# A change to a kernel

A Trainium2 kernel in Tile. Each change is traced through the code before it is run; then its result is given, and at the end why.

## The inputs

From the reference program:

~~~python
D_MODEL = 2048
BATCH = 1
SEQ = 256
DEPTH = 1
Q_BLOCK = 128
ROPE_THETA = 10000.0
NORM_EPS = 1e-6
MLA_HEADS = 8
MLA_NOPE_DIM = 128
MLA_ROPE_DIM = 64
MLA_V_DIM = 128
MLA_Q_LORA = 512
MLA_KV_LORA = 256
MLA_OUT = MLA_HEADS * MLA_V_DIM
DIFF_HEADS = 4
DIFF_HEAD_DIM = 128
DIFF_V_DIM = 2 * DIFF_HEAD_DIM
DIFF_W = DIFF_HEADS * 2 * DIFF_HEAD_DIM
DIFF_OUT = DIFF_HEADS * DIFF_V_DIM
MIX_WIDTH = MLA_OUT + DIFF_OUT
IN_SPLITS = (MLA_Q_LORA, MLA_KV_LORA, MLA_ROPE_DIM, DIFF_W, DIFF_W, DIFF_W)
IN_WIDTH = sum(IN_SPLITS)
MEM_TOKENS = 256
X_HEADS = 4
X_HEAD_DIM = 128
X_WIDTH = X_HEADS * X_HEAD_DIM
FFN_HIDDEN = int(math.ceil(8 * D_MODEL / 3 / 256) * 256)
kernel_name = "hybrid_mla_diffattn_parallel_heads_encoder"
_drawn_inputs = setup_inputs
def setup_inputs(seed: int = 0) -> dict:
    key = jax.random.key(seed)
    ks = iter(jax.random.split(key, 40))
    def dense(shape):
        return jax.random.normal(next(ks), shape, jnp.float32) * (shape[-2] ** -0.5)
    def gain(n):
        return 1.0 + 0.02 * jax.random.normal(next(ks), (DEPTH, n), jnp.float32)
    x = jax.random.normal(next(ks), (BATCH, SEQ, D_MODEL), jnp.float32)
    mem = jax.random.normal(next(ks), (BATCH, MEM_TOKENS, D_MODEL), jnp.float32)
    offsets = jax.random.randint(next(ks), (BATCH, 1), 0, 1024, dtype=jnp.int32)
    positions = jnp.arange(SEQ, dtype=jnp.int32)[None, :] + offsets
    return {
        "x": x,
        "mem": mem,
        "positions": positions,
        "g_mix": gain(D_MODEL),
        "w_in": dense((DEPTH, D_MODEL, IN_WIDTH)),
        "g_q_lat": gain(MLA_Q_LORA),
        "w_uq": dense((DEPTH, MLA_Q_LORA, MLA_HEADS * (MLA_NOPE_DIM + MLA_ROPE_DIM))),
        "g_kv_lat": gain(MLA_KV_LORA),
        "w_ukv": dense((DEPTH, MLA_KV_LORA, MLA_HEADS * (MLA_NOPE_DIM + MLA_V_DIM))),
        "lambda_q1": 0.1 * jax.random.normal(next(ks), (DEPTH, DIFF_HEAD_DIM), jnp.float32),
        "lambda_k1": 0.1 * jax.random.normal(next(ks), (DEPTH, DIFF_HEAD_DIM), jnp.float32),
        "lambda_q2": 0.1 * jax.random.normal(next(ks), (DEPTH, DIFF_HEAD_DIM), jnp.float32),
        "lambda_k2": 0.1 * jax.random.normal(next(ks), (DEPTH, DIFF_HEAD_DIM), jnp.float32),
        "g_diff_sub": gain(DIFF_V_DIM),
        "w_out": dense((DEPTH, MIX_WIDTH, D_MODEL)),
        "g_xattn": gain(D_MODEL),
        "g_mem": gain(D_MODEL),
        "w_xq": dense((DEPTH, D_MODEL, X_WIDTH)),
        "w_xk": dense((DEPTH, D_MODEL, X_WIDTH)),
        "w_xv": dense((DEPTH, D_MODEL, X_WIDTH)),
        "w_xo": dense((DEPTH, X_WIDTH, D_MODEL)),
        "g_ffn": gain(D_MODEL),
        "w_gate": dense((DEPTH, D_MODEL, FFN_HIDDEN)),
        "w_up": dense((DEPTH, D_MODEL, FFN_HIDDEN)),
        "w_down": dense((DEPTH, FFN_HIDDEN, D_MODEL)),
        "g_final": 1.0 + 0.02 * jax.random.normal(next(ks), (D_MODEL,), jnp.float32),
    }
def setup_inputs(seed=0):
    import zlib
    import numpy as np
    out = dict(_drawn_inputs(seed))
    spreads = {}
    factors = {'g_mix': 2.87,
     'g_q_lat': 8.0,
     'g_kv_lat': 8.0,
     'lambda_q1': 2.891,
     'g_diff_sub': 4.916,
     'g_xattn': 8.0,
     'g_mem': 8.0,
     'g_ffn': 4.186,
     'g_final': 2.716}
    for name, (base, spread) in spreads.items():
        noise = np.random.default_rng([zlib.crc32(name.encode()), seed]).standard_normal(out[name].shape)
        drawn = base * np.exp(spread * noise) if base else spread * noise
        out[name] = __import__('jax').numpy.asarray(drawn.astype(out[name].dtype))
    for name, factor in factors.items():
        out[name] = (out[name] * factor).astype(out[name].dtype)
    return out
~~~

## The kernel

This version passes the check below. Parts that the changes do not touch are left out, as marked.

~~~python
import math
from contextlib import ExitStack
import numpy as np
import concourse.bass as bass
import concourse.tile as tile
from concourse import mybir
from concourse.masks import make_identity
from concourse._compat import with_exitstack
F32 = mybir.dt.float32
F32R = mybir.dt.float32r
BF16 = mybir.dt.bfloat16
I32 = mybir.dt.int32
AF = mybir.ActivationFunctionType
ALU = mybir.AluOpType
AX = mybir.AxisListType
P = 128
S = 256
NT = S // P
D = 2048
KT = D // P
NH = 8
DN = 128
DR = 64
QL = 512
KVL = 256
DH = 4
DD = 128
DV = 256
XH = 4
XD = 128
FF = 5632
NFC = FF // 512
NPC = (FF - 512) // 1024
GU_KINDS = "PPWPWPPP"
DN_KINDS = "PP" + "PPPW" * NPC
PLAIN, SUMS = ((0, 0), (0, 1), (1, 0), (1, 1)), ((0, 1), (0, 0), (1, 1), (1, 0))
EPS = 1e-6
LAMBDA_INIT = 0.8 - 0.6 * math.exp(-0.3 * 0)
RMAGIC = 12582912.0
class Split:
    def __init__(self, h, l):
        self.h, self.l = h, l
    def __getitem__(self, idx):
        return Split(self.h[idx], self.l[idx])
def turn_constants(n=5):
    from fractions import Fraction
    pi = Fraction(314159265358979323846264338327950288419716939937510582097494459, 10**62)
    left = 1 / (2 * pi)
    parts = []
    for _ in range(n):
        e = math.floor(math.log2(abs(float(left))))
        q = Fraction(2) ** (e - 11)
        v = round(left / q) * q
        parts.append(float(v))
        left -= v
    return parts
@with_exitstack
def encoder_block(ctx: ExitStack, tc: tile.TileContext, a, out):
    nc = tc.nc
    PS = bass.MemoryType.PSUM
    const = ctx.enter_context(tc.tile_pool(name="const", bufs=1))
    wp = ctx.enter_context(tc.tile_pool(name="wp", bufs=3))
    act = ctx.enter_context(tc.tile_pool(name="act", bufs=24))
    sb = ctx.enter_context(tc.tile_pool(name="sb", bufs=2))
    small = ctx.enter_context(tc.tile_pool(name="small", bufs=4))
    pacc = ctx.enter_context(tc.tile_pool(name="pacc", bufs=4, space=PS))
    pps = ctx.enter_context(tc.tile_pool(name="pps", bufs=4, space=PS))
    tables = ExitStack()
    tp = tables.enter_context(tc.tile_pool(name="tp", bufs=1))
    def mm(o, l, r, start, stop):
        nc.tensor.matmul(o, l.h, r.h, start=start, stop=False)
        nc.tensor.matmul(o, l.h, r.l, start=False, stop=False)
        nc.tensor.matmul(o, l.l, r.h, start=False, stop=stop)
    last_split, last_cast = [None], [None]
    def split_into(dst, src, scale=None):
        if scale is None:
            last_cast[0] = nc.scalar.copy(out=dst.h, in_=src).ins
            last_split[0] = nc.vector.tensor_tensor(out=dst.l, in0=src, in1=dst.h.bitcast(F32), op=ALU.subtract).ins
        else:
            nc.scalar.activation(dst.h, src, AF.Copy, scale=scale)
            nc.vector.scalar_tensor_tensor(
                out=dst.l, in0=src, scalar=scale, in1=dst.h.bitcast(F32), op0=ALU.mult, op1=ALU.subtract
            )
    def act_tile(shape=(P, 4, S), name="act"):
        return Split(
            act.tile(list(shape), F32R, name=name + "_h", tag="act"),
            act.tile(list(shape), F32R, name=name + "_l", tag="act"),
        )
    def weights(src, fine=False, pool=None, before_k=None, cut=None, raw=None):
        nk, ncols = src.shape[1:]
        begun = raw is not None
        if not begun:
            raw = wp.tile([P, 2048], F32, name="wraw", tag="wraw", bufs=3)
        raw = raw[:, :nk * ncols].rearrange("p (k c) -> p k c", k=nk)
        step = 1 if fine else nk
        for k in range(0, nk, step):
            if before_k is not None:
                before_k(k)
            if begun and k == 0:
                continue
            tc.keep_in_program_order(nc.sync.dma_start(out=raw[:, k:k + step, :], in_=src[:, k:k + step, :]))
        ks = []
        step = max(1, 1024 // ncols // 2 * 2)
        for k in range(0, nk, step):
            n = min(step, nk - k)
            if pool:
                w = pool((P, n, ncols), "w")
            else:
                w = [wp.tile([P, 1024], F32R, name=x, tag=x, bufs=4)[:, :n * ncols].rearrange("p (k c) -> p k c", k=n)
                     for x in ("wh", "wl")]
                w = Split(*w)
            if fine:
                for j in range(n):
                    for c in ([slice(0, ncols)] if cut is None or k + j else [slice(0, cut), slice(cut, ncols)]):
                        split_into(w[:, j, c], raw[:, k + j, c])
            else:
                split_into(w, raw[:, k:k + n, :])
            ks += [w[:, j, :] for j in range(n)]
        return ks
    def project(actT, pieces, before=None, fine=0):
        accs = [pacc.tile([P, 512], F32, name="acc", tag="acc") for _ in range(NT)]
        ncols = pieces[0].shape[2]
        nk = sum(src.shape[1] for src in pieces)
        kt = 0
        for i, src in enumerate(pieces):
            if before is not None:
                before(i)
            for w in weights(src, i < fine):
                x = actT(kt)
                for tt in range(NT):
                    mm(accs[tt][:, :ncols], x[tt] if isinstance(x, tuple) else x[:, tt * P:(tt + 1) * P], w,
                       start=kt == 0, stop=kt == nk - 1)
                kt += 1
        return accs
    def nat(name):
        return sb.tile([P, 512], F32, name=name, tag="nat", bufs=7)
    def ps_tile(name):
        return pps.tile([P, 512], F32, name=name, tag="ps")
    def rstd_of(ms, eps, name):
        cols = ms.shape[-1]
        r = small.tile([P, cols], F32, name=name, tag=name, bufs=2)
        nc.vector.tensor_scalar(out=r, in0=ms, scalar1=eps, scalar2=None, op0=ALU.add)
        nc.gpsimd.tensor_tensor(out=r, in0=r, in1=mhalf[:, :cols], op=ALU.pow)
        return r
    def meansq(src, dst, cols, n):
        junk = sb.tile([P, 512], BF16, name="junk", tag="junk", bufs=1)
        nc.scalar.activation(junk[:, :cols], src, AF.Square, scale=n ** -0.5, accum_out=dst)
    LAT = KVL + DR
    lat_raw = wp.tile([P, 2048], F32, name="wraw", tag="wraw", bufs=3)
    for c0, c1 in ((0, QL), (QL, QL + LAT)):
        tc.keep_in_program_order(nc.scalar.dma_start(out=lat_raw[:, c0:c1], in_=a["w_in_lat"][0, :, 0, c0:c1]))
    warm = nat("warm")[:, :256]
    nc.vector.memset(warm, 0.0)
    first = small.tile([P, 1], F32, name="first", bufs=1)
    nc.scalar.copy(out=first, in_=warm[:, :1])
    warm = warm.bitcast(BF16)
    wps = pps.tile([P, 512], F32, name="wps", tag="ps")
    for _ in range(8):
        nc.tensor.matmul(wps, warm[:, :P], warm, start=True, stop=True)
    gains = const.tile([P, 74], F32, name="gains")
    g_mix, g_q, g_kv = gains[:, 0:16], gains[:, 16:20], gains[:, 20:22]
    g_x, g_m, g_f = gains[:, 22:38], gains[:, 38:54], gains[:, 54:70]
    NF = DR // 2 + DD // 2
    posi = const.tile([P, NT], I32, name="posi")
    invf = const.tile([P, NF], F32, name="invf")
    ident = const.tile([P, P], F32, name="ident")
    make_identity(nc, ident)
    mhalf = const.tile([P, 8], F32, name="mhalf")
    nc.gpsimd.memset(mhalf, -0.5)
    class Transposed:
        def __init__(self, src, g, name, first=None):
            self.src, self.g, self.name, self.pieces, self.first = src, g, name, [], first
        def load(self, i, k=0, n=4):
            if k == 0:
                self.pieces.append(act_tile(name=self.name))
            t = self.pieces[i]
            raw = act.tile([P, 4, S], F32, name="xraw", tag="act")
            tc.keep_in_program_order(nc.sync.dma_start(out=raw[:, :n, :], in_=self.src[i, :, k:k + n, :]))
            if i == k == 0 and self.first is not None:
                self.first()
            for j in range(n):
                kt = 4 * i + k + j
                split_into(t[:, k + j, :], raw[:, j, :], self.g[:, kt:kt + 1])
        def load_one(self, k):
            self.load(0, k, 1)
        def __call__(self, kt):
            return self.pieces[kt // 4][:, kt % 4, :]
    x_res = [const.tile([P, D], F32, name=f"xres{tt}") for tt in range(NT)]
    xss = small.tile([P, NT, 4], F32, name="xss", tag="xss", bufs=1)
    x0T = Transposed(a["xT"], g_mix, "x0T",
                     lambda: tc.keep_in_program_order(nc.sync.dma_start(out=gains, in_=a["gains"])))
    w_in = a["w_in"]
    acc_q = [pacc.tile([P, 512], F32, name="acc", tag="acc") for _ in range(NT)]
    acc_kv = [ps_tile("acckv") for _ in range(NT)]
    for i in range(8):
        if i == 1:
            x0T.load(0, 2, 2)
        elif i and i % 2 == 0:
            x0T.load(i // 2)
        if i == 3:
            tc.keep_in_program_order(nc.sync.dma_start(out=posi, in_=a["pos"]))
            tc.keep_in_program_order(nc.sync.dma_start(out=invf, in_=a["invf"].partition_broadcast(P)))
        if i >= 6:
            tc.keep_in_program_order(
                nc.sync.dma_start(out=x_res[i - 6], in_=a["x"][(i - 6) * P:(i - 5) * P, :]))
        for k, w in enumerate(weights(a["w_in_lat"][i], i == 0, before_k=x0T.load_one if i == 0 else None,
                                      cut=QL if i == 0 else None, raw=lat_raw if i == 0 else None)):
            xk = x0T(2 * i + k)
            for tt in range(NT):
                x = xk[:, tt * P:(tt + 1) * P]
                mm(acc_q[tt], x, w[:, :QL], i + k == 0, i == 7 and k == 1)
                mm(acc_kv[tt][:, :LAT], x, w[:, QL:], i + k == 0, i == 7 and k == 1)
    posf = const.tile([P, NT], F32, name="posf")
    nc.gpsimd.tensor_copy(out=posf, in_=posi)
    ang = tp.tile([P, NT, NF], F32, name="ang")
    for tt in range(NT):
        nc.gpsimd.tensor_scalar(out=ang[:, tt, :], in0=invf, scalar1=posf[:, tt:tt + 1], scalar2=None, op0=ALU.mult)
    a1r = tp.tile([P, NT, NF], F32R, name="a1r")
    nc.gpsimd.tensor_copy(out=a1r, in_=ang)
    a1 = a1r.bitcast(F32)
    a2 = tp.tile([P, NT, NF], F32, name="a2")
    nc.gpsimd.tensor_tensor(out=a2, in0=ang, in1=a1, op=ALU.subtract)
    turns = tp.tile([P, NT, NF], F32, name="turns")
    prod = tp.tile([P, NT, NF], F32, name="prod")
    def less_whole(dst, src):
        nc.gpsimd.tensor_scalar(out=ang, in0=src, scalar1=RMAGIC, scalar2=-RMAGIC, op0=ALU.add, op1=ALU.add)
        nc.gpsimd.tensor_tensor(out=dst, in0=src, in1=ang, op=ALU.subtract)
    cs = turn_constants()
    terms = [(a1, cs[4]), (a2, cs[3]), (a1, cs[3]), (a2, cs[2]), (a1, cs[2]), (a2, cs[1]), (a1, cs[1]), (a2, cs[0]),
             (a1, cs[0])]
    for n, (part, c) in enumerate(terms):
        dst = turns if n == 0 else prod
        nc.gpsimd.tensor_scalar(out=dst, in0=part, scalar1=c, scalar2=None, op0=ALU.mult)
        if n >= 4:
            less_whole(prod, prod)
        if n:
            nc.gpsimd.tensor_tensor(out=turns, in0=turns, in1=prod, op=ALU.add)
    less_whole(turns, turns)
    nc.gpsimd.tensor_scalar(out=prod, in0=turns, scalar1=0.25, scalar2=None, op0=ALU.add)
    less_whole(prod, prod)
    def rope(dst, src, c_t, s_t, heads, half):
        n = heads * 2 * half
        sv = src.rearrange("p (g t f) -> p g t f", g=heads, t=2)
        dv = dst.rearrange("p (g t f) -> p g t f", g=heads, t=2)
        tmp = nat("ropetmp")
        tv = tmp[:, :n].rearrange("p (g t f) -> p g t f", g=heads, t=2)
        for h in range(2):
            nc.vector.tensor_tensor(out=tv[:, :, h, :], in0=sv[:, :, 1 - h, :],
                                    in1=s_t[:, h, :].unsqueeze(1).to_broadcast([P, heads, half]), op=ALU.mult)
            nc.vector.tensor_tensor(out=dv[:, :, h, :], in0=sv[:, :, h, :],
                                    in1=c_t[:, h, :].unsqueeze(1).to_broadcast([P, heads, half]), op=ALU.mult)
        nc.vector.tensor_tensor(out=dst, in0=dst, in1=tmp[:, :n], op=ALU.add)
    def transposed(dst, src, tt, n, gain=None, raw=None):
        pt = ps_tile("pt")
        for j in range(n):
            nc.tensor.transpose(out=pt[:, j * P:(j + 1) * P], in_=src[:, j * P:(j + 1) * P], identity=ident)
        pv = pt[:, :n * P].rearrange("p (j t) -> p j t", t=P)
        if gain is not None:
            g = nat("gT").rearrange("p (j t) -> p j t", t=P) if raw is None else raw[:, :, tt * P:(tt + 1) * P]
            nc.vector.tensor_tensor(out=g[:, :n, :], in0=pv, in1=gain.unsqueeze(2).to_broadcast([P, n, P]),
                                    op=ALU.mult)
            pv = g[:, :n, :]
        split_into(dst[:, :n, tt * P:(tt + 1) * P], pv)
    def rms_rows(c, src, tt, width, n, name):
        nc.vector.tensor_scalar(out=c[:, :width], in0=src[:, :width], scalar1=rstd1[:, tt:tt + 1], scalar2=None,
                                op0=ALU.mult)
        ss = small.tile([P, 1], F32, name="ss", tag="ss")
        meansq(c[:, :n], ss, n, n)
        r = rstd_of(ss, EPS, name)
        nc.vector.tensor_scalar(out=c[:, :n], in0=c[:, :n], scalar1=r, scalar2=None, op0=ALU.mult)
    def diff_project(half, which):
        return project(x0T, [w_in[2 * which + half, i] for i in range(4)])
# ... lines 273 to 275 left out
    for tt in range(NT):
        for c in range(4):
            meansq(x_res[tt][:, c * 512:(c + 1) * 512], xss[:, tt, c:c + 1], 512, D)
    xs1 = small.tile([P, NT], F32, name="xs1", tag="xs1", bufs=1)
    nc.vector.reduce_sum(out=xs1, in_=xss, axis=AX.X)
    rstd1 = rstd_of(xs1, EPS, "rstd1")
    two_pi = float(np.nextafter(np.float32(2 * math.pi), np.float32(0)))
    cosr = const.tile([P, NT, 2, DR // 2], F32, name="cosr")
    sinr = const.tile([P, NT, 2, DR // 2], F32, name="sinr")
    cosd = const.tile([P, NT, 2, DD // 2], F32, name="cosd")
    sind = const.tile([P, NT, 2, DD // 2], F32, name="sind")
    def latents_normalized():
        cqs = [nat("cq") for _ in range(NT)]
        for tt in range(NT):
            rms_rows(cqs[tt], acc_q[tt], tt, QL, QL, "rq")
        with tc.issue_after(last_cast[0]):
            for c_t, s_t, f0, f1 in ((cosr, sinr, 0, DR // 2), (cosd, sind, DR // 2, NF)):
                for h in range(2):
                    nc.scalar.activation(s_t[:, :, h, :], turns[:, :, f0:f1], AF.Sin, scale=two_pi if h else -two_pi)
                    nc.scalar.activation(c_t[:, :, h, :], prod[:, :, f0:f1], AF.Sin, scale=two_pi)
        for t in (cosd, sind):
            for tt in range(NT):
                nc.gpsimd.tensor_scalar(out=t[:, tt], in0=t[:, tt], scalar1=rstd1[:, tt:tt + 1], scalar2=None,
                                        op0=ALU.mult)
        ckvs = [nat("ckv") for _ in range(NT)]
        for tt in range(NT):
            rms_rows(ckvs[tt], acc_kv[tt], tt, KVL + DR, KVL, "rkv")
        for tt in range(NT):
            transposed(cqT, cqs[tt], tt, 4, g_q)
        for tt in range(NT):
            c = ckvs[tt]
            kr = nat("kr")
            nc.gpsimd.memset(kr[:, 64:192], 0.0)
            rope(kr[:, 0:64], c[:, 256:320], cosr[:, tt], sinr[:, tt], 1, 32)
            nc.gpsimd.tensor_copy(out=kr[:, 192:256], in_=kr[:, 0:64])
            transposed(ckvT, c, tt, 2, g_kv)
            transposed(krT, kr, tt, 2)
# ... lines 313 to 315 left out
    soft = soft_pool.enter_context(tc.tile_pool(name="soft", bufs=2))
    def diff_rope(acc):
        t = act_tile(name="dT")
        for tt in range(NT):
            n = nat("dn")
            rope(n, acc[tt], cosd[:, tt], sind[:, tt], 4, 64)
            transposed(t, n, tt, 4)
        return t
    def values(accs, r=None, n=512):
        t = act_tile((P, NT, 512), name="val")
        for tt in range(NT):
            split_into(t[:, tt, :n], accs[tt][:, :n], None if r is None else r[:, tt:tt + 1])
        return t
    def stationary(wk, xT, nk, name):
        t = act_tile(name=name)
        for hp in range(2):
            ps = ps_tile(name)
            for j in range(2):
                h = hp * 2 + j
                for kt in range(nk):
                    mm(ps[:, j * S:(j + 1) * S], wk[kt][:, h * P:(h + 1) * P], xT[:, kt, :],
                       kt == 0, kt == nk - 1)
            split_into(t[:, 2 * hp:2 * hp + 2, :], ps.rearrange("p (j t) -> p j t", j=2))
        return t
    qrT = act_tile(name="qrT")
    acc = project(lambda kt: cqT[:, kt, :], [a["w_uq_r"]])
    qrs = []
    for tt in range(NT):
# ... lines 344 to 355 left out
    def scores(qs, ks):
        ps = ps_tile("psc")
        for tt in range(NT):
            for n, (q, k) in enumerate(zip(qs, ks)):
                mm(ps[:, tt * S:(tt + 1) * S], q[:, tt * P:(tt + 1) * P], k, n == 0, n == len(qs) - 1)
        return ps.rearrange("p (t k) -> p t k", t=NT)
    def softmax_parts(ps, scale):
        nm = small.tile([P, NT], F32, name="nm", tag="nm", bufs=4)
        nc.vector.tensor_reduce(out=nm, in_=ps, axis=AX.X, op=ALU.max, negate=True)
        nc.vector.tensor_scalar(out=nm, in0=nm, scalar1=scale, scalar2=None, op0=ALU.mult)
        e = soft.tile([P, NT, S], F32, name="e", tag="e", bufs=4)
        ssum = small.tile([P, NT], F32, name="ssum", tag="ssum", bufs=4)
        for tt in range(NT):
            nc.scalar.activation(e[:, tt, :], ps[:, tt, :], AF.Exp, bias=nm[:, tt:tt + 1], scale=scale,
                                 accum_out=ssum[:, tt:tt + 1])
        r = small.tile([P, NT], F32, name="rs", tag="rs", bufs=4)
        nc.vector.reciprocal(out=r, in_=ssum)
        return e, r
    def prob_T(p, t=None):
        pt = ps_tile("ppt")
        for kt in range(NT):
            for tt in range(NT):
                nc.tensor.transpose(out=pt[:, kt * S + tt * P:kt * S + (tt + 1) * P],
                                    in_=p[:, tt, kt * P:(kt + 1) * P], identity=ident)
        if t is None:
            t = Split(soft.tile([P, NT, S], F32R, name="pT_h", tag="pT_h", bufs=2),
                      soft.tile([P, NT, S], F32R, name="pT_l", tag="pT_l", bufs=2))
        split_into(t, pt.rearrange("p (k q) -> p k q", k=NT))
        return t
    def softmax(ps, scale):
        e, r = softmax_parts(ps, scale)
        for tt in range(NT):
            nc.vector.tensor_scalar(out=e[:, tt, :], in0=e[:, tt, :], scalar1=r[:, tt:tt + 1], scalar2=None,
                                    op0=ALU.mult)
        return e
    def heads_out(dst, pTs, v, h):
        po = ps_tile("po")
        for j in range(2):
            for kt in range(NT):
                mm(po[:, j * S:(j + 1) * S], v[:, kt, (h + j) * P:(h + j + 1) * P], pTs[j][:, kt, :],
                   kt == 0, kt == NT - 1)
        split_into(dst, po.rearrange("p (j t) -> p j t", j=2))
    mixT = []
    for hg in range(2):
        t = act_tile(name="mixT")
        mixT.append(t)
        for hp in range(2):
            ps = [scores([qT[hg][:, h, :], qrT[:, 2 * hg + hp, :]], [kT[hg][:, h, :], krT[:, h % 2, :]])
                  for h in (2 * hp, 2 * hp + 1)]
            pTs = [prob_T(softmax(s, (DN + DR) ** -0.5)) for s in ps]
            heads_out(t[:, 2 * hp:2 * hp + 2, :], pTs, vv[hg], 2 * hp)
    lamv = nat("lamv").rearrange("p (n f) -> p n f", n=4)
    tc.keep_in_program_order(nc.sync.dma_start(out=lamv, in_=a["lam"].partition_broadcast(P)))
    nc.gpsimd.tensor_tensor(out=lamv[:, 0::2, :], in0=lamv[:, 0::2, :], in1=lamv[:, 1::2, :], op=ALU.mult)
    ldot = const.tile([P, 2], F32, name="ldot")
    nc.vector.reduce_sum(out=ldot, in_=lamv[:, 0::2, :], axis=AX.X)
    lexp = const.tile([P, 2], F32, name="lexp")
    nc.scalar.activation(lexp, ldot, AF.Exp)
    neg_lam = const.tile([P, 1], F32, name="neg_lam")
    nc.vector.scalar_tensor_tensor(out=neg_lam, in0=lexp[:, 1:2], scalar=-LAMBDA_INIT, in1=lexp[:, 0:1],
                                   op0=ALU.add, op1=ALU.subtract)
    gdb = const.tile([P, DV], F32, name="gdb")
    tc.keep_in_program_order(nc.sync.dma_start(out=gdb, in_=a["g_diff_sub"].partition_broadcast(P)))
    nc.gpsimd.tensor_scalar(out=gdb, in0=gdb, scalar1=1.0 - LAMBDA_INIT, scalar2=None, op0=ALU.mult)
    def diff_attend(dq, dk, dv):
        mT = act_tile(name="diffT")
        ps_ = []
        for hh in range(2):
            (e1, r1), (e2, r2) = [
                softmax_parts(scores([dq[:, 2 * hh + c, :]], [dk[:, 2 * hh + c, :]]), DD ** -0.5) for c in range(2)]
            nr2 = small.tile([P, NT], F32, name="nr2", tag="nr2")
            nc.vector.tensor_scalar(out=nr2, in0=r2, scalar1=neg_lam, scalar2=None, op0=ALU.mult)
            for tt in range(NT):
                nc.vector.tensor_scalar(out=e1[:, tt, :], in0=e1[:, tt, :], scalar1=r1[:, tt:tt + 1], scalar2=None,
                                        op0=ALU.mult)
                nc.vector.scalar_tensor_tensor(out=e1[:, tt, :], in0=e2[:, tt, :], scalar=nr2[:, tt:tt + 1],
                                               in1=e1[:, tt, :], op0=ALU.mult, op1=ALU.add)
            ps_.append(e1)
        for hh in range(2):
            pT = prob_T(ps_[hh])
            po = ps_tile("pod")
            for tt in range(NT):
                for kt in range(NT):
                    mm(po[:, tt * DV:(tt + 1) * DV], pT[:, kt, tt * P:(tt + 1) * P],
                       dv[:, kt, hh * DV:(hh + 1) * DV], kt == 0, kt == NT - 1)
            ss = small.tile([P, NT], F32, name="ssd", tag="ssd")
            for tt in range(NT):
                meansq(po[:, tt * DV:(tt + 1) * DV], ss[:, tt:tt + 1], DV, DV)
            r = rstd_of(ss, 1e-5, "rd")
            on = nat("on")
            for tt in range(NT):
                nc.vector.scalar_tensor_tensor(out=on[:, tt * DV:(tt + 1) * DV], in0=po[:, tt * DV:(tt + 1) * DV],
                                               scalar=r[:, tt:tt + 1], in1=gdb, op0=ALU.mult, op1=ALU.mult)
            pt = ps_tile("pdt")
            for e in range(2):
                for tt in range(NT):
                    nc.tensor.transpose(out=pt[:, e * S + tt * P:e * S + (tt + 1) * P],
                                        in_=on[:, tt * DV + e * P:tt * DV + (e + 1) * P], identity=ident)
            split_into(mT[:, 2 * hh:2 * hh + 2, :], pt.rearrange("p (e t) -> p e t", e=2))
        return mT
    def add_out(accs, oc):
        for tt in range(NT):
            xs = x_res[tt][:, oc * 512:(oc + 1) * 512]
            nc.vector.tensor_tensor(out=xs, in0=xs, in1=accs[tt], op=ALU.add)
    def add_mix(piece_of, xT, n):
        for oc in range(4):
            add_out(project(xT, [piece_of(oc, i) for i in range(n)]), oc)
# ... lines 463 to 474 left out
    acc = project(mT, [a["w_xk"][i] for i in range(4)], before=mT.load)
    mss = small.tile([P, NT, 4], F32, name="mss", tag="mss", bufs=1)
    for tt in range(NT):
        for c in range(2):
            mn = act.tile([P, 1024], F32, name="mn", tag="act")
# ... lines 480 to 482 left out
    ms1 = small.tile([P, NT], F32, name="ms1", tag="ms1", bufs=1)
# ... lines 484 to 486 left out
    for tt in range(NT):
# ... lines 488 to 490 left out
    def residual_T(src_accs, gain, name, raws=None):
        pieces = []
        ssq = small.tile([P, NT, 4], F32, name=name + "ss", tag=name + "ss", bufs=1)
        for oc in range(4):
            accs = src_accs(oc)
            t = act_tile(name=name)
            if raws is not None:
                raws.append(act.tile([P, 4, S], F32, name=name + "_f", tag="act"))
            for tt in range(NT):
                xs = x_res[tt][:, oc * 512:(oc + 1) * 512]
                nc.vector.tensor_tensor(out=xs, in0=xs, in1=accs[tt], op=ALU.add)
                transposed(t, xs, tt, 4, gain[:, 4 * oc:4 * oc + 4], raws and raws[oc])
                meansq(xs, ssq[:, tt, oc:oc + 1], 512, D)
            pieces.append(t)
        s1 = small.tile([P, NT], F32, name=name + "s1", tag=name + "s1", bufs=1)
        nc.vector.reduce_sum(out=s1, in_=ssq, axis=AX.X)
        r = rstd_of(s1, EPS, name + "r")
        return (lambda kt: pieces[kt // 4][:, kt % 4, :]), r
    x1T, rstdx = residual_T(
        lambda oc: project(lambda kt: diff1[:, kt, :], [a["w_out"][1, oc, 1]]), g_x, "x1T")
    acc = project(x1T, [a["w_xq"][i] for i in range(4)])
    xqT = act_tile(name="xqT")
    for tt in range(NT):
        n = nat("xq")
        nc.vector.tensor_scalar(out=n, in0=acc[tt], scalar1=rstdx[:, tt:tt + 1], scalar2=None, op0=ALU.mult)
        transposed(xqT, n, tt, 4)
    pxT = [act_tile(name="pxT") for _ in range(2)]
# ... lines 518 to 522 left out
    for half in range(2):
        heads_out(xoT[:, 2 * half:2 * half + 2, :], [pxT[half][:, 0:2, :], pxT[half][:, 2:4, :]], xv, 2 * half)
    x2raw = []
    x2T, rstdf = residual_T(
        lambda oc: project(lambda kt: xoT[:, kt, :], [a["w_xo"][oc, 0]]), g_f, "x2T", x2raw)
    soft_pool.close()
    wsum = ctx.enter_context(tc.tile_pool(name="wsum", bufs=1))
    def pair_raw(src):
        raw = wp.tile([P, 2048], F32, name="wraw", tag="wraw", bufs=3)
        raw = raw.rearrange("p (b c) -> p b c", b=4)
        tc.keep_in_program_order(nc.sync.dma_start(out=raw, in_=src))
        return raw
    def w_tile(n=2, pool=None):
        pool, tags, bufs = (wp, ("wh", "wl"), 4) if pool is None else (pool, ("wh2", "wl2"), 1)
        return Split(*[pool.tile([P, 1024], F32R, name=x, tag=x, bufs=bufs)[:, :n * 512].rearrange(
            "p (b c) -> p b c", b=n) for x in tags])
    def split_blocks(src, pool=None):
        w = w_tile(src.shape[1], pool)
        split_into(w, src)
        return w
    class Pair:
        def __init__(self, plain=None, forms=None):
            self.plain, self.forms = plain, forms
        def at(self, k, tt):
            return self.plain[:, k, tt * P:(tt + 1) * P] if self.forms is None else self.forms[:, 2 * tt + k, :]
    def summed_pair(a0, a1, in_psum=False):
        f = act_tile((P, 8, P), name="forms")
        s = nat("sums").rearrange("p (n t) -> p n t", n=4)
        a21 = a1[:, 0, :]
        if in_psum:
            a21 = nat("a21")[:, :P]
            nc.scalar.copy(out=a21, in_=a1[:, 0, :])
        nc.vector.tensor_tensor(out=s[:, 0, :], in0=a21, in1=a1[:, 1, :], op=ALU.subtract)
        nc.vector.tensor_tensor(out=s[:, 1, :], in0=a0[:, 0, :], in1=s[:, 0, :], op=ALU.subtract)
        nc.vector.tensor_tensor(out=s[:, 2, :], in0=a0[:, 0, :], in1=a21, op=ALU.subtract)
        nc.vector.tensor_tensor(out=s[:, 3, :], in0=a0[:, 1, :], in1=s[:, 1, :], op=ALU.subtract)
        split_into(f[:, 0:2, :], a0)
        split_into(f[:, 2:4, :], a1)
        split_into(f[:, 4:8, :], s)
        return Pair(forms=f)
    def wide_project(pairs, src, order, leave, join):
        accs = [[pacc.tile([P, 512], F32, name="acc", tag="acc") for _ in range(2)] for _ in range(NT)]
        used = [[False] * 2 for _ in range(NT)]
        summed = [i for i in order if pairs[i].forms is not None]
        Q = {}
        for n, i in enumerate(order):
            stop = n == len(order) - 1
            raw = pair_raw(src[i])
            if i not in summed:
                w = [split_blocks(raw[:, 2 * k:2 * k + 2, :]) for k in range(2)]
                for tt in range(NT):
                    for oc in range(2):
                        for k in range(2):
                            mm(accs[tt][oc], pairs[i].at(k, tt), w[k][:, oc, :], not used[tt][oc], stop and k == 1)
                            used[tt][oc] = True
                continue
            if i == summed[0]:
                Q = {q: ps_tile(f"q{q}") for q in (1, 5, 7, 6)}
            t = wsum.tile([P, 4, 512], F32, name="tsum", tag="tsum", bufs=1)
            b11 = split_blocks(raw[:, 1:3, :])
            nc.vector.tensor_tensor(out=t[:, 0:2, :], in0=raw[:, 1:3, :],
                                    in1=raw[:, 0:1, :].to_broadcast([P, 2, 512]), op=ALU.add)
            t13 = split_blocks(t[:, 0:2, :])
            b21 = split_blocks(raw[:, 3:4, :])
            nc.vector.tensor_tensor(out=t[:, 2, :], in0=t[:, 0, :], in1=raw[:, 2, :], op=ALU.add)
            nc.vector.tensor_tensor(out=t[:, 3, :], in0=t[:, 2, :], in1=raw[:, 3, :], op=ALU.add)
            t24 = split_blocks(t[:, 2:4, :], wsum)
            own = i == summed[0], i == summed[-1]
            A11, A12, A21, A22, S5, S6, S7, S3 = [pairs[i].forms[:, n, :] for n in range(8)]
            mm(Q[1], A11, b11[:, 0, :], *own)
            mm(accs[0][1], S3, b11[:, 1, :], False, stop)
            mm(Q[5], S5, t13[:, 0, :], *own)
            mm(Q[7], S7, t13[:, 1, :], *own)
            mm(accs[0][0], A12, b21[:, 0, :], False, stop)
            mm(Q[6], S6, t24[:, 0, :], *own)
            mm(accs[1][0], A22, t24[:, 1, :], False, stop)
            if i == summed[-1]:
                leave(Q)
        for tt in range(NT):
            for oc in range(2):
                join(tt, oc, accs[tt][oc])
    def wide_result(pairs, src, order):
        res = []
        def leave(Q):
            res[:] = [act.tile([P, 2, 512], F32, name=f"res{tt}", tag="act") for tt in range(NT)]
            q1, x, v, y = res[0][:, 0, :], res[0][:, 1, :], res[1][:, 0, :], res[1][:, 1, :]
            nc.scalar.copy(out=q1, in_=Q[1])
            nc.vector.tensor_tensor(out=v, in0=Q[6], in1=q1, op=ALU.subtract)
            nc.vector.tensor_tensor(out=x, in0=Q[5], in1=v, op=ALU.add)
            nc.vector.tensor_tensor(out=v, in0=v, in1=Q[7], op=ALU.subtract)
            nc.vector.tensor_tensor(out=y, in0=Q[5], in1=v, op=ALU.add)
        def join(tt, oc, acc):
            r = res[tt][:, oc, :]
            nc.vector.tensor_tensor(out=r, in0=acc, in1=r, op=ALU.subtract if (tt, oc) == (1, 0) else ALU.add)
        wide_project(pairs, src, order, leave, join)
        return res
    def wide_add(pairs, src, order, oc0, done=None):
        def x(tt, oc):
            return x_res[tt][:, (oc0 + oc) * 512:(oc0 + oc + 1) * 512]
        def leave(Q):
            v, u = nat("v"), nat("u")
            nc.scalar.copy(out=u, in_=Q[1])
            nc.vector.tensor_tensor(out=v, in0=Q[6], in1=u, op=ALU.subtract)
            nc.vector.tensor_tensor(out=x(0, 0), in0=x(0, 0), in1=Q[1], op=ALU.add)
            nc.vector.tensor_tensor(out=u, in0=Q[5], in1=v, op=ALU.add)
            nc.vector.tensor_tensor(out=v, in0=v, in1=Q[7], op=ALU.subtract)
            nc.vector.tensor_tensor(out=x(1, 1), in0=x(1, 1), in1=Q[5], op=ALU.add)
            nc.vector.tensor_tensor(out=x(0, 1), in0=x(0, 1), in1=u, op=ALU.add)
            nc.vector.tensor_tensor(out=x(1, 0), in0=x(1, 0), in1=v, op=ALU.subtract)
            nc.vector.tensor_tensor(out=x(1, 1), in0=x(1, 1), in1=v, op=ALU.add)
        def join(tt, oc, acc):
            nc.vector.tensor_tensor(out=x(tt, oc), in0=x(tt, oc), in1=acc, op=ALU.add)
            if done is not None:
                done(tt, oc0 + oc)
        wide_project(pairs, src, order, leave, join)
    def normalized_pairs():
        rb = nat("rb")
        rps = ps_tile("rps")
        for tt in range(NT):
# ... lines 642 to 645 left out
        for xr in x2raw:
            nc.vector.tensor_tensor(out=xr, in0=xr, in1=rrow[:, :S].unsqueeze(1).to_broadcast([P, 4, S]), op=ALU.mult)
        pairs = []
        t, n = None, 4
        for i, kind in enumerate(GU_KINDS):
            xr = x2raw[i // 2][:, i % 2 * 2:i % 2 * 2 + 2, :]
            if kind == "P":
                if n == 4:
                    t, n = act_tile(name="x2n"), 0
                split_into(t[:, n:n + 2, :], xr)
                pairs.append(Pair(t[:, n:n + 2, :]))
                n += 2
            else:
                pairs.append(summed_pair(xr[:, :, :P], xr[:, :, P:]))
        return pairs
    def narrow_chunk(c):
        ga = project(x2T, [a["w_gate0"][0, i] for i in range(4)])
        xn = normalized_pairs()
        ua = project(x2T, [a["w_up0"][0, i] for i in range(4)])
        t = act_tile(name="hT")
        for tt in range(NT):
            r = rstdf[:, tt:tt + 1]
            sg = nat("sg")
            nc.scalar.activation(sg, ga[tt], AF.Sigmoid, scale=r)
            nc.vector.scalar_tensor_tensor(out=sg, in0=ga[tt], scalar=r, in1=sg, op0=ALU.mult, op1=ALU.mult)
            h = nat("h")
            nc.vector.scalar_tensor_tensor(out=h, in0=ua[tt], scalar=r, in1=sg, op0=ALU.mult, op1=ALU.mult)
            transposed(t, h, tt, 4)
        return [Pair(t[:, 0:2, :]), Pair(t[:, 2:4, :])], xn
    GU_SEQ = list(range(len(GU_KINDS)))
    def wide_chunk(c, spare):
        g = wide_result(xn, a["w_gu"][c, 0], GU_SEQ)
        for tt in range(NT):
            for oc in range(2):
                sg = nat("sg")
                gs = g[tt][:, oc, :]
                nc.scalar.activation(sg, gs, AF.Sigmoid)
                nc.vector.tensor_tensor(out=gs, in0=gs, in1=sg, op=ALU.mult)
        u = wide_result(xn, a["w_gu"][c, 1], GU_SEQ)
        t = act_tile(name="hT")
        pts = []
        for oc in range(2):
            for tt in range(NT):
                h = u[tt][:, oc, :]
                nc.vector.tensor_tensor(out=h, in0=h, in1=g[tt][:, oc, :], op=ALU.mult)
                if oc == 0:
                    transposed(t, h, tt, 4)
                    continue
                pt = ps_tile("pt")
                for j in range(4):
                    nc.tensor.transpose(out=pt[:, j * P:(j + 1) * P], in_=h[:, j * P:(j + 1) * P], identity=ident)
                pts.append(pt.rearrange("p (j t) -> p j t", t=P))
                split_into(spare[:, :, tt * P:(tt + 1) * P], pts[tt][:, 0:2, :])
        return [Pair(t[:, 0:2, :]), Pair(t[:, 2:4, :]), Pair(spare),
                summed_pair(pts[0][:, 2:4, :], pts[1][:, 2:4, :], True)]
    fss = small.tile([P, NT, 7], F32, name="fss", tag="fss", bufs=1)
# ... lines 702 to 704 left out
    for gi, (chunks, order) in enumerate(groups):
# ... lines 706 to 711 left out
        src = [a["w_dn"][h, pair0:pair0 + len(hp)] for h in range(2)]
# ... lines 713 to 717 left out
        gfb = [act.tile([P, 1024], F32, name="gfb", tag="act") for _ in range(2)]
        for c in range(2):
            nc.gpsimd.dma_start(out=gfb[c], in_=a["g_final"][:, c * 1024:(c + 1) * 1024].partition_broadcast(P))
        def final(tt, oc):
            xs = x_res[tt][:, oc * 512:(oc + 1) * 512]
            meansq(xs, fss[:, tt, oc:oc + 1], 512, D)
            nc.gpsimd.tensor_tensor(out=xs, in0=xs, in1=gfb[oc // 2][:, oc % 2 * 512:(oc % 2 + 1) * 512], op=ALU.mult)
        def xT(kt):
            return tuple(hp[kt // 2].at(kt % 2, tt) for tt in range(NT))
        wide_add(hp, src[0], order, 0, final)
        for oc in (2, 3):
# ... lines 729 to 734 left out
            accs = [(pacc.tile([P, 512], F32, name="acc", tag="acc"), ps_tile("acc2")) for _ in range(NT)]
# ... lines 736 to 738 left out
            def last_mm(tt, h, kt, w, stop):
                mm(accs[tt][h][:, :256], xT(kt)[tt], w[:, h * 256:(h + 1) * 256], kt == 0, stop)
# ... lines 741 to 749 left out
            for tt in range(NT):
# ... lines 751 to 763 left out
                rf = small.tile([P, 1], F32, name="rf", tag="rf")
# ... lines 765 to 774 left out
                nc.sync.dma_start(out=orow[:, 1152:], in_=xr[:, 1152:])
def _pieces(w, ncols=512, nk=4):
    k, n = w.shape
    return w.reshape(k // (nk * P), nk, P, n // ncols, ncols).transpose(3, 0, 2, 1, 4)
def _pairs(w, order):
    k, n = w.shape
    b = w.reshape(k // 256, 2, P, n // 1024, 2, 512).transpose(3, 0, 2, 1, 4, 5)
    return np.stack([np.stack([b[:, i, :, r, c] for r, c in (SUMS if kind == "W" else PLAIN)], axis=2)
                     for i, kind in enumerate(order)], axis=1)
def _by_partition(v):
    return v.reshape(-1, P).T
# ... lines 786 to 794 left out
    invf = np.concatenate(
        [(10000.0 ** (-np.arange(0, d, 2, dtype=np.float64) / d)).astype(np.float32) for d in (DR, DD)])
# ... lines 797 to 826 left out
def kernel(**inputs):
# ... lines 828 to 831 left out
    aps = {
        n: nc.dram_tensor(f"in_{n}", v.shape, mybir.dt.from_np(v.dtype), kind="ExternalInput").ap()
        for n, v in arrays.items()
    }
    out = nc.dram_tensor("out_0", (S, D), F32, kind="ExternalOutput").ap()
# ... lines 837 to 841 left out
~~~

## The check

Each version is built for the chip and then run in the instruction-level simulator with its race detector on. The run must end, and the outputs must be finite and agree with the reference within bounds. A version can fail by a data race, a semaphore race, a deadlock, NaN or inf, wrong values, a read of memory that it has not written, or a refusal by the build. The simulator fills memory that was never written with NaN and refuses most reads of bytes that still belong to an earlier tile. Tile gives a tile its slot at its first write; tiles of one tag take their slots in the order in which the code first writes them, while other ready work may be reordered; a deadlock over slots is found when the kernel is built. The race detector takes semaphore waits and drains, with what follows from them, as order. Queue order serves between TensorE's matmuls and transposes, except in the row-tile case below; on another engine it does not order a compute instruction's write after an earlier compute instruction's read, whatever the distance. It also counts as data races, when nothing orders them, two engines on one PSUM bank and 32-partition quadrant, reads included; two matmuls from different row tiles of one tiling mode into one bank and quadrant; and two Pool instructions in which different Q7 cores both read or both write the same 16 partitions, the cores being counted from each operand's start partition. A wait on an engine's compute instruction covers its earlier compute instructions. Most reads of SBUF or PSUM bytes last written under another tensor's name are refused, padding included.

## Change 1, to the kernel above

~~~diff
--- before.py
+++ after.py
@@ -59,12 +59,14 @@
     nc = tc.nc
     PS = bass.MemoryType.PSUM
     const = ctx.enter_context(tc.tile_pool(name="const", bufs=1))
-    wp = ctx.enter_context(tc.tile_pool(name="wp", bufs=3))
+    wp = ctx.enter_context(tc.tile_pool(name="wp", bufs=1))
     act = ctx.enter_context(tc.tile_pool(name="act", bufs=24))
     sb = ctx.enter_context(tc.tile_pool(name="sb", bufs=2))
     small = ctx.enter_context(tc.tile_pool(name="small", bufs=4))
     pacc = ctx.enter_context(tc.tile_pool(name="pacc", bufs=4, space=PS))
     pps = ctx.enter_context(tc.tile_pool(name="pps", bufs=4, space=PS))
+    attention = ExitStack()
+    early = attention.enter_context(tc.tile_pool(name="early", bufs=1))
     tables = ExitStack()
     tp = tables.enter_context(tc.tile_pool(name="tp", bufs=1))
     def mm(o, l, r, start, stop):
@@ -86,11 +88,28 @@
             act.tile(list(shape), F32R, name=name + "_h", tag="act"),
             act.tile(list(shape), F32R, name=name + "_l", tag="act"),
         )
+    class Ring:
+        def __init__(self, name, cols, dtype):
+            self.name, self.cols, self.dtype, self.slots, self.made = name, cols, dtype, [], 0
+        def more(self, pool, n):
+            self.slots = [(pool, f"{self.name}{self.made + i}") for i in range(n)] + self.slots
+            self.made += n
+        def next(self, name=None):
+            self.slots.append(self.slots.pop(0))
+            pool, tag = self.slots[-1]
+            return pool.tile([P, self.cols], self.dtype, name=name or self.name, tag=tag, bufs=1)
+    w_raw, w_high, w_low = Ring("wraw", 2048, F32), Ring("wh", 1024, F32R), Ring("wl", 1024, F32R)
+    w_raw.more(wp, 3)
+    w_high.more(wp, 4)
+    w_low.more(wp, 4)
+    nat_pool = [early, 7]
+    def split_tile(n, ncols):
+        return Split(*[ring.next()[:, :n * ncols].rearrange("p (k c) -> p k c", k=n) for ring in (w_high, w_low)])
     def weights(src, fine=False, pool=None, before_k=None, cut=None, raw=None):
         nk, ncols = src.shape[1:]
         begun = raw is not None
         if not begun:
-            raw = wp.tile([P, 2048], F32, name="wraw", tag="wraw", bufs=3)
+            raw = w_raw.next()
         raw = raw[:, :nk * ncols].rearrange("p (k c) -> p k c", k=nk)
         step = 1 if fine else nk
         for k in range(0, nk, step):
@@ -103,12 +122,7 @@
         step = max(1, 1024 // ncols // 2 * 2)
         for k in range(0, nk, step):
             n = min(step, nk - k)
-            if pool:
-                w = pool((P, n, ncols), "w")
-            else:
-                w = [wp.tile([P, 1024], F32R, name=x, tag=x, bufs=4)[:, :n * ncols].rearrange("p (k c) -> p k c", k=n)
-                     for x in ("wh", "wl")]
-                w = Split(*w)
+            w = pool((P, n, ncols), "w") if pool else split_tile(n, ncols)
             if fine:
                 for j in range(n):
                     for c in ([slice(0, ncols)] if cut is None or k + j else [slice(0, cut), slice(cut, ncols)]):
@@ -133,7 +147,8 @@
                 kt += 1
         return accs
     def nat(name):
-        return sb.tile([P, 512], F32, name=name, tag="nat", bufs=7)
+        pool, bufs = nat_pool
+        return pool.tile([P, 512], F32, name=name, tag="nat", bufs=bufs)
     def ps_tile(name):
         return pps.tile([P, 512], F32, name=name, tag="ps")
     def rstd_of(ms, eps, name):
@@ -146,7 +161,7 @@
         junk = sb.tile([P, 512], BF16, name="junk", tag="junk", bufs=1)
         nc.scalar.activation(junk[:, :cols], src, AF.Square, scale=n ** -0.5, accum_out=dst)
     LAT = KVL + DR
-    lat_raw = wp.tile([P, 2048], F32, name="wraw", tag="wraw", bufs=3)
+    lat_raw = w_raw.next()
     for c0, c1 in ((0, QL), (QL, QL + LAT)):
         tc.keep_in_program_order(nc.scalar.dma_start(out=lat_raw[:, c0:c1], in_=a["w_in_lat"][0, :, 0, c0:c1]))
     warm = nat("warm")[:, :256]
@@ -161,8 +176,8 @@
     g_mix, g_q, g_kv = gains[:, 0:16], gains[:, 16:20], gains[:, 20:22]
     g_x, g_m, g_f = gains[:, 22:38], gains[:, 38:54], gains[:, 54:70]
     NF = DR // 2 + DD // 2
-    posi = const.tile([P, NT], I32, name="posi")
-    invf = const.tile([P, NF], F32, name="invf")
+    posi = early.tile([P, NT], I32, name="posi")
+    invf = early.tile([P, NF], F32, name="invf")
     ident = const.tile([P, P], F32, name="ident")
     make_identity(nc, ident)
     mhalf = const.tile([P, 8], F32, name="mhalf")
@@ -210,7 +225,7 @@
                 x = xk[:, tt * P:(tt + 1) * P]
                 mm(acc_q[tt], x, w[:, :QL], i + k == 0, i == 7 and k == 1)
                 mm(acc_kv[tt][:, :LAT], x, w[:, QL:], i + k == 0, i == 7 and k == 1)
-    posf = const.tile([P, NT], F32, name="posf")
+    posf = early.tile([P, NT], F32, name="posf")
     nc.gpsimd.tensor_copy(out=posf, in_=posi)
     ang = tp.tile([P, NT, NF], F32, name="ang")
     for tt in range(NT):
@@ -280,10 +295,10 @@
     nc.vector.reduce_sum(out=xs1, in_=xss, axis=AX.X)
     rstd1 = rstd_of(xs1, EPS, "rstd1")
     two_pi = float(np.nextafter(np.float32(2 * math.pi), np.float32(0)))
-    cosr = const.tile([P, NT, 2, DR // 2], F32, name="cosr")
-    sinr = const.tile([P, NT, 2, DR // 2], F32, name="sinr")
-    cosd = const.tile([P, NT, 2, DD // 2], F32, name="cosd")
-    sind = const.tile([P, NT, 2, DD // 2], F32, name="sind")
+    cosr = early.tile([P, NT, 2, DR // 2], F32, name="cosr")
+    sinr = early.tile([P, NT, 2, DR // 2], F32, name="sinr")
+    cosd = early.tile([P, NT, 2, DD // 2], F32, name="cosd")
+    sind = early.tile([P, NT, 2, DD // 2], F32, name="sind")
     def latents_normalized():
         cqs = [nat("cq") for _ in range(NT)]
         for tt in range(NT):
@@ -414,7 +429,7 @@
     neg_lam = const.tile([P, 1], F32, name="neg_lam")
     nc.vector.scalar_tensor_tensor(out=neg_lam, in0=lexp[:, 1:2], scalar=-LAMBDA_INIT, in1=lexp[:, 0:1],
                                    op0=ALU.add, op1=ALU.subtract)
-    gdb = const.tile([P, DV], F32, name="gdb")
+    gdb = early.tile([P, DV], F32, name="gdb")
     tc.keep_in_program_order(nc.sync.dma_start(out=gdb, in_=a["g_diff_sub"].partition_broadcast(P)))
     nc.gpsimd.tensor_scalar(out=gdb, in0=gdb, scalar1=1.0 - LAMBDA_INIT, scalar2=None, op0=ALU.mult)
     def diff_attend(dq, dk, dv):
@@ -526,20 +541,19 @@
     x2T, rstdf = residual_T(
         lambda oc: project(lambda kt: xoT[:, kt, :], [a["w_xo"][oc, 0]]), g_f, "x2T", x2raw)
     soft_pool.close()
-    wsum = ctx.enter_context(tc.tile_pool(name="wsum", bufs=1))
-    def pair_raw(src):
-        raw = wp.tile([P, 2048], F32, name="wraw", tag="wraw", bufs=3)
-        raw = raw.rearrange("p (b c) -> p b c", b=4)
-        tc.keep_in_program_order(nc.sync.dma_start(out=raw, in_=src))
-        return raw
-    def w_tile(n=2, pool=None):
-        pool, tags, bufs = (wp, ("wh", "wl"), 4) if pool is None else (pool, ("wh2", "wl2"), 1)
-        return Split(*[pool.tile([P, 1024], F32R, name=x, tag=x, bufs=bufs)[:, :n * 512].rearrange(
-            "p (b c) -> p b c", b=n) for x in tags])
-    def split_blocks(src, pool=None):
-        w = w_tile(src.shape[1], pool)
-        split_into(w, src)
-        return w
+    attention.close()
+    late = ctx.enter_context(tc.tile_pool(name="late", bufs=1))
+    nat_pool[:] = late, 3
+    w_high.more(late, 3)
+    w_low.more(late, 3)
+    def split_blocks(x):
+        blocks = []
+        for i in range(0, x.shape[1], 2):
+            n = min(2, x.shape[1] - i)
+            w = split_tile(n, 512)
+            split_into(w, x[:, i:i + n, :])
+            blocks += [w[:, j, :] for j in range(n)]
+        return blocks
     class Pair:
         def __init__(self, plain=None, forms=None):
             self.plain, self.forms = plain, forms
@@ -567,35 +581,34 @@
         Q = {}
         for n, i in enumerate(order):
             stop = n == len(order) - 1
-            raw = pair_raw(src[i])
+            raw = w_raw.next().rearrange("p (b c) -> p b c", b=4)
+            tc.keep_in_program_order(nc.sync.dma_start(out=raw, in_=src[i]))
             if i not in summed:
-                w = [split_blocks(raw[:, 2 * k:2 * k + 2, :]) for k in range(2)]
+                w = split_blocks(raw)
                 for tt in range(NT):
                     for oc in range(2):
                         for k in range(2):
-                            mm(accs[tt][oc], pairs[i].at(k, tt), w[k][:, oc, :], not used[tt][oc], stop and k == 1)
+                            mm(accs[tt][oc], pairs[i].at(k, tt), w[2 * k + oc], not used[tt][oc], stop and k == 1)
                             used[tt][oc] = True
                 continue
             if i == summed[0]:
                 Q = {q: ps_tile(f"q{q}") for q in (1, 5, 7, 6)}
-            t = wsum.tile([P, 4, 512], F32, name="tsum", tag="tsum", bufs=1)
-            b11 = split_blocks(raw[:, 1:3, :])
-            nc.vector.tensor_tensor(out=t[:, 0:2, :], in0=raw[:, 1:3, :],
-                                    in1=raw[:, 0:1, :].to_broadcast([P, 2, 512]), op=ALU.add)
-            t13 = split_blocks(t[:, 0:2, :])
-            b21 = split_blocks(raw[:, 3:4, :])
-            nc.vector.tensor_tensor(out=t[:, 2, :], in0=t[:, 0, :], in1=raw[:, 2, :], op=ALU.add)
-            nc.vector.tensor_tensor(out=t[:, 3, :], in0=t[:, 2, :], in1=raw[:, 3, :], op=ALU.add)
-            t24 = split_blocks(t[:, 2:4, :], wsum)
+            t = late.tile([P, 3, 512], F32, name="tsum", tag="tsum", bufs=1)
+            for o, x, y in ((t[:, 0, :], raw[:, 0, :], raw[:, 2, :]), (raw[:, 0, :], raw[:, 0, :], raw[:, 1, :])):
+                nc.vector.tensor_tensor(out=o, in0=x, in1=y, op=ALU.add)
+            t1, b11, b22, b21 = split_blocks(raw)
+            for o, x, y in ((t[:, 1, :], raw[:, 0, :], raw[:, 2, :]), (t[:, 2, :], t[:, 1, :], raw[:, 3, :])):
+                nc.vector.tensor_tensor(out=o, in0=x, in1=y, op=ALU.add)
+            t3, t2, t4 = split_blocks(t)
             own = i == summed[0], i == summed[-1]
             A11, A12, A21, A22, S5, S6, S7, S3 = [pairs[i].forms[:, n, :] for n in range(8)]
-            mm(Q[1], A11, b11[:, 0, :], *own)
-            mm(accs[0][1], S3, b11[:, 1, :], False, stop)
-            mm(Q[5], S5, t13[:, 0, :], *own)
-            mm(Q[7], S7, t13[:, 1, :], *own)
-            mm(accs[0][0], A12, b21[:, 0, :], False, stop)
-            mm(Q[6], S6, t24[:, 0, :], *own)
-            mm(accs[1][0], A22, t24[:, 1, :], False, stop)
+            mm(Q[1], A11, b11, *own)
+            mm(Q[5], S5, t1, *own)
+            mm(accs[0][1], S3, b22, False, stop)
+            mm(accs[0][0], A12, b21, False, stop)
+            mm(Q[7], S7, t3, *own)
+            mm(Q[6], S6, t2, *own)
+            mm(accs[1][0], A22, t4, False, stop)
             if i == summed[-1]:
                 leave(Q)
         for tt in range(NT):
@@ -666,8 +679,7 @@
         for tt in range(NT):
             r = rstdf[:, tt:tt + 1]
             sg = nat("sg")
-            nc.scalar.activation(sg, ga[tt], AF.Sigmoid, scale=r)
-            nc.vector.scalar_tensor_tensor(out=sg, in0=ga[tt], scalar=r, in1=sg, op0=ALU.mult, op1=ALU.mult)
+            nc.scalar.activation(sg, ga[tt], AF.Silu, scale=r)
             h = nat("h")
             nc.vector.scalar_tensor_tensor(out=h, in0=ua[tt], scalar=r, in1=sg, op0=ALU.mult, op1=ALU.mult)
             transposed(t, h, tt, 4)
@@ -677,10 +689,7 @@
         g = wide_result(xn, a["w_gu"][c, 0], GU_SEQ)
         for tt in range(NT):
             for oc in range(2):
-                sg = nat("sg")
-                gs = g[tt][:, oc, :]
-                nc.scalar.activation(sg, gs, AF.Sigmoid)
-                nc.vector.tensor_tensor(out=gs, in0=gs, in1=sg, op=ALU.mult)
+                nc.scalar.activation(g[tt][:, oc, :], g[tt][:, oc, :], AF.Silu)
         u = wide_result(xn, a["w_gu"][c, 1], GU_SEQ)
         t = act_tile(name="hT")
         pts = []
~~~

### Trace

1. The hunks, in order.
- `wp` default `bufs` goes from 3 to 1. A stack `attention` holds a pool `early`, opened before `tp`.
- Class `Ring` appears: one tag per slot, `bufs=1`. `w_raw` has 3 slots, `w_high` and `w_low` 4 each. `weights` uses `w_high` and `w_low` through `split_tile`.
- `nat` takes its pool from `nat_pool`, at first `early` with 7 buffers.
- `posi`, `invf`, `posf`, the four rope tables and `gdb` move from `const` to `early`.
- After `soft_pool.close()`: `attention.close()`, pool `late`, `nat` down to 3, rings up by 3, a new `split_blocks`. `pair_raw`, `w_tile` and `wsum` go.
- `wide_project`: `tsum` shrinks to three blocks, `raw[:, 0, :]` is overwritten by a sum, and matmuls are reordered.
- Sigmoid and multiply become `AF.Silu`, in both chunk functions.

2. Ring mechanics. `self.slots.append(self.slots.pop(0))` then `self.slots[-1]`: trips 1 to 4 of `w_high` give wh0, wh1, wh2, wh3, and trip 5 gives wh0 again. That is a reuse distance of four. `w_raw` gives wraw0, wraw1, wraw2, wraw0. `lat_raw` takes wraw0, and `weights(..., raw=lat_raw)` skips `next`, so no slot is wasted. High and low rings are always advanced together in `split_tile`. The default `bufs=1` of `wp` does not reach these tiles, since `next` names `bufs=1` and a distinct tag.

3. Adding slots. `self.slots = [...] + self.slots` puts wh4, wh5, wh6 in front, and `self.made` is 4, so no tag repeats. The next seven calls give wh4, wh5, wh6, then the old four starting with the oldest. Could one pair need more slots than exist? A "W" pair takes two from `split_blocks(raw)` and two from `split_blocks(t)`, four of seven; a "P" pair takes two. All matmuls of a pair follow its own splits, so reuse waits only on an earlier pair. No slot cycle follows.

4. Pool nesting. `early` is opened, then `tp`, and `soft` comes later. The close of `tables` lies in left-out lines. The printed `soft_pool.close()` precedes `attention.close()`, which is last-in first-out if `tables` is closed before `soft` opens, as the passing arrangement suggests. `late` then takes the freed region. Which `early` tiles are read later? `gdb` is read only in `diff_attend`; the rope tables only in `rope` calls for queries and keys; `posi`, `invf` and `posf` only in angle code. `rstd1`, `ident`, `mhalf`, `gains` and `neg_lam` stay in other pools. The new tenants `nat`, `wh4..6`, `wl4..6` and `tsum` are written before they are read.

5. Half-used weight tiles. `split_blocks(t)` has `x.shape[1] == 3`, so i=0 gives n=2 and i=2 gives n=1. `split_tile(1, 512)` views `[:, :512]`, and `split_into` writes both h and l over all of it. The matmuls read `w[:, 0, :]` only. No unwritten half is read.

6. Plain blocks. `PLAIN` places (r, c) at 2r + c. The old code used block `2k + oc`; the new `w[2 * k + oc]` is the same. First trip k=0, oc=0 reads block 0; the last, k=1, oc=1, block 3. Equal.

7. Summed blocks. Call the raw blocks R0 to R3. Old products: Q1 with R1; acc01 with R2; Q5 with R0+R1; Q7 with R0+R2; acc00 with R3; Q6 with R0+R1+R2; acc10 with R0+R1+R2+R3. In the new code t0 = R0+R2 is formed first, while R0 is still original; then raw0 becomes R0+R1. Splitting raw gives `t1, b11, b22, b21` = R0+R1, R1, R2, R3. Then t[1] = raw0+R2 = R0+R1+R2, and t[2] = t[1]+R3. `t3, t2, t4` = R0+R2, R0+R1+R2, R0+R1+R2+R3. Each reordered matmul gets the same operand as before. The addition order also matches up to commutation.

8. Does the overwrite of `raw[:, 0, :]` race? Its earlier reader is the VectorE add into t[0], and its earlier writer the DMA. The output and `in0` are the same elements in the same order. The Trainium skill's VectorE page warns that queueing alone does not make a same-engine read after write safe; here both accesses go through one named tile, whose read and write dependencies Tile tracks, and the later ScalarE and VectorE splits name that tile too. The next load into this slot comes three pairs later and waits on all readers. `tsum` with `bufs=1` waits on the two splits of the previous t, which wait for no slots but weight slots. Closed.

9. PSUM. Q1, Q5, Q7, Q6 remain four `ps` tiles, and four `acc` tiles remain. `own` opens and closes each Q at the same indices. In `accs[0][1]` and the like start is False, preceded by "P" pairs in `GU_KINDS` and `DN_KINDS` order. Only the order among different banks changes.

10. Three `nat` buffers. `wide_add.leave` holds v and u: two. `summed_pair` with `in_psum` holds s and a21: two. `narrow_chunk` holds sg and h. `normalized_pairs` holds rb, with lines 642 to 645 left out. `transposed` without gain takes none. Could old holders persist? Each is consumed by a tensor_tensor, split or matmul that needs no later nat tile. No printed place needs four.

11. Silu. `activation(sg, ga[tt], AF.Silu, scale=r)` is silu(r·ga), that is r·ga·sigmoid(r·ga), the old product. In the wide chunk, input and output are the same SBUF slice, one element at a time. The Trainium skill's ScalarE page lists `Silu` among the functions and states func(scale·in + bias). Accuracy of its table is not stated there. Finite either way.

12. Space during attention: what left `const` and `sb` entered `early`, so the sum is unchanged. Late phase, small tiles taken as 32-byte multiples: const 16384+320+512+32+32+32+32 = 17344; `wp` 24576+32768 = 57344; `act` 24·4096 = 98304; junk 1024; printed `small` tags, with one more for the memory rstd, about 1696. Subtotal 175712. `late`: nat 6144, wh and wl 24576, tsum 6144, together 36864. It fits by a few hundred bytes; without padding the margin is over a kilobyte.

13. Is that margin solid? The earlier peak was 175712 + 14336 (nat) + 4544 (moved tiles) + 16384 (soft) = 210976, so an unseen permanent tile of about 300 to 1,800 bytes would have passed before and not now. No printed line shows one.

14. Weighing: the algebra, slots and lifetimes close. The riskiest new access is the in-place sum in `raw[:, 0, :]`, closed by t[0] being formed first and by tracked dependencies on one tile. The remaining exposure is a refusal for space, with `Silu` precision far behind. The forecast is a pass.

Verdict before the run: it passes the check (chance of passing: 77 in 100).

### Result

The version passed the check. It also gave the right result on a Trainium2 chip.

## Why change 1 passed

A near version deadlocked:

~~~text
DeadlockException: Deadlock detected!
Tile ropetmp_710 (needed by I-711, InstTensorTensor from kernel.py::266) is waiting for a slot of tag 'nat0' of pool 'sb' (bufs=1); all of that tag's slots are held by ckv_652.
Tile wh_965 (needed by I-967, InstTensorCopy from kernel.py::79) is waiting for a slot of tag 'wh2' of pool 'wp' (bufs=1); all of that tag's slots are held by wh_821.
Tile wh_969 (needed by I-971, InstTensorCopy from kernel.py::79) is waiting for a slot of tag 'wh3' of pool 'wp' (bufs=1); all of that tag's slots are held by wh_825.
[cut]
~~~

From that version to this one:

~~~diff
--- before.py
+++ after.py
@@ -95,6 +95,4 @@
             self.slots = [(pool, f"{self.name}{self.made + i}") for i in range(n)] + self.slots
             self.made += n
-        def less(self, pool):
-            self.slots = [x for x in self.slots if x[0] is not pool]
         def next(self, name=None):
             self.slots.append(self.slots.pop(0))
@@ -105,7 +103,5 @@
     w_high.more(wp, 4)
     w_low.more(wp, 4)
-    nats = Ring("nat", 512, F32)
-    nats.more(sb, 3)
-    nats.more(early, 4)
+    nat_pool = [early, 7]
     def split_tile(n, ncols):
         return Split(*[ring.next()[:, :n * ncols].rearrange("p (k c) -> p k c", k=n) for ring in (w_high, w_low)])
@@ -152,5 +148,6 @@
         return accs
     def nat(name):
-        return nats.next(name)
+        pool, bufs = nat_pool
+        return pool.tile([P, 512], F32, name=name, tag="nat", bufs=bufs)
     def ps_tile(name):
         return pps.tile([P, 512], F32, name=name, tag="ps")
@@ -545,7 +542,7 @@
         lambda oc: project(lambda kt: xoT[:, kt, :], [a["w_xo"][oc, 0]]), g_f, "x2T", x2raw)
     soft_pool.close()
-    nats.less(early)
     attention.close()
     late = ctx.enter_context(tc.tile_pool(name="late", bufs=1))
+    nat_pool[:] = late, 3
     w_high.more(late, 3)
     w_low.more(late, 3)
~~~

`latents_normalized` most easily breaks: `ckvs` is held across the trips that draw `kr` and `ropetmp`.

The near version made `nats` a Ring of one-buffer tags in fixed turn: `nat3` to `nat6`, then `nat0` to `nat2`. From the printed calls, `warm` takes `nat3`, the two `cq` `nat4` and `nat5`, the two `ckv` `nat6` and `nat0`, the two `gT` `nat1` and `nat2`. Trip tt=0 draws `nat3` (`kr`), `nat4` (`ropetmp`), `nat5` (`gT`). At tt=1 `kr` gets `nat6` and `ropetmp` gets `nat0`, still held by its own source: the write into `tv` reads `ckv`, and `transposed(ckvT, c, tt, 2, g_kv)` reads it later. That is a cycle on any schedule, and the message names it: `ropetmp_710` waits for `nat0`, held by `ckv_652`. The `wh` waits are likely consequences, since those rings stay in the passing version.

Here `nat_pool = [early, 7]` and `tag="nat", bufs=bufs` let `ropetmp` take any free slot of seven, for instance one left by `cq`. The deciding rule, that tiles of one tag share `bufs` slots while a one-buffer tag waits for that one holder, comes from Tile; the message shows its second half.

The trace in hindsight. Steps 3, 7 and 10 carried the forecast; the seven-buffer attention phase, where the near version broke, was never walked.

Step 4, "`gdb` is read only in `diff_attend`; the rope tables only in `rope` calls", is false: Pool `tensor_scalar` calls also read `gdb`, `cosd` and `sind` in place, all before the close.

Step 10, "needs no later nat tile", is false: `h` is first written while `sg` is held, `s` while `a21` is, `v` while `u` is. That makes two of three, so it still fits.

The sums recount: step 12 to 212576 and a margin of a few hundred bytes, step 13 to 210976. Step 4 on `tables`, step 10 on `rb` and step 13 rested on left-out lines. The pass settles space, pool closing and `Silu` accuracy here.

To carry over. When a shared multi-buffer tag becomes a rotation of one-buffer tags, walk the turns and check that no tile's fixed slot is held by a tile that its own first write still reads.
